# A change to a kernel

A Trainium2 kernel in raw Bass. Each change is traced through the code before it is run; then its result is given, and at the end why.

## The inputs

From the reference program:

~~~python
D_MODEL = 1024
BATCH = 1
SEQ = 256
DEPTH = 2
DEC_BATCH = 8
DEC_SEQ = 8
PAST_LEN = 2048
PAGE_SIZE = 128
N_META = 16
SSD_EXPAND = 2
D_INNER = SSD_EXPAND * D_MODEL
HEAD_DIM = 64
N_HEADS = D_INNER // HEAD_DIM
N_GROUPS = 4
D_STATE = 128
CONV_K = 4
CONV_DIM = D_INNER + 2 * N_GROUPS * D_STATE
CHUNK = 128
POOL_WINDOWS = (2, 4, 8, 16)
N_POOL_GROUPS = 4
POOL_DIM = D_MODEL
POOL_GROUP_DIM = POOL_DIM // N_POOL_GROUPS
MAX_WIN = 16
D_FF = ((8 * D_MODEL // 3 + 127) // 128) * 128
IN_COLS = D_INNER + CONV_DIM + N_HEADS + POOL_DIM + 2 * D_MODEL
EPS = 1e-6
kernel_name = 'hybrid_ssd_pool_macaron_decode_step'
~~~

The reference program's inputs, by name, type and shape:

~~~text
x_prompt: float32 [1, 256, 1024]
x_sample: float32 [8, 8, 1024]
state_ssm: float32 [2, 8, 32, 64, 128]
state_conv: float32 [2, 8, 3, 3072]
state_pool: float32 [2, 8, 15, 1024]
meta_tokens: float32 [16, 1024]
ln_ffn1_pre: float32 [2, 1024]
ln_ffn1_post: float32 [2, 1024]
ffn1_w_in: float32 [2, 1024, 5632]
ffn1_w_out: float32 [2, 2816, 1024]
ln_mix_pre: float32 [2, 1024]
ln_mix_post: float32 [2, 1024]
w_in: float32 [2, 1024, 8224]
conv_w: float32 [2, 4, 3072]
conv_b: float32 [2, 3072]
dt_bias: float32 [2, 32]
a_log: float32 [2, 32]
d_skip: float32 [2, 32]
ssd_norm: float32 [2, 2048]
w_ssd_branch: float32 [2, 2048, 1024]
pool_w: float32 [2, 4, 256, 256]
pool_scale: float32 [2, 1024]
w_pool_branch: float32 [2, 1024, 1024]
w_out: float32 [2, 1024, 1024]
ln_ffn2_pre: float32 [2, 1024]
ln_ffn2_post: float32 [2, 1024]
ffn2_w_in: float32 [2, 1024, 5632]
ffn2_w_out: float32 [2, 2816, 1024]
~~~

## The kernel

This version passes the check below. Parts that the changes do not touch are left out, as marked.

~~~python
from contextlib import ExitStack
import concourse.bass as bass
from concourse import mybir
from concourse.alu_op_type import AluOpType as ALU
ACT = mybir.ActivationFunctionType
F32 = mybir.dt.float32
F32R = mybir.dt.float32r
P = 128
D_MODEL, D_FF, D_INNER, DEPTH = 1024, 2816, 2048, 2
N_HEADS, HEAD_DIM, N_GROUPS, D_STATE = 32, 64, 4, 128
SEQS, STEPS, N_META, SEQ = 8, 8, 16, 256
CONV_K, MAX_WIN = 4, 16
EPS = 1e-6
KD, KF, KI = D_MODEL // P, D_FF // P, D_INNER // P
SAMPLE = SEQS * STEPS
T = SAMPLE + N_META + SEQ
CHUNKS = [(0, SAMPLE + N_META), (SAMPLE + N_META, P), (SAMPLE + N_META + P, P)]
NXBC = KI + 2 * N_GROUPS
HIST = CONV_K - 1
CSTRIDE = STEPS + HIST
CW = SEQS * CSTRIDE + HIST + N_META + SEQ
CP = SEQS * CSTRIDE
PHIST = MAX_WIN - 1
PSTRIDE = STEPS + PHIST
PW = SEQS * PSTRIDE + PHIST + N_META + SEQ
PP = SEQS * PSTRIDE
CKEEP = HIST * (SEQS + 1)
PKEEP = PHIST * (SEQS + 1)
UT = 8
RING = 4
# ... lines 31 to 37 left out
G_CW = G_CB + NXBC
G_DTB = G_CW + CONV_K * NXBC
G_AL = G_DTB + N_HEADS
NPAR = G_AL + N_HEADS
C_ID = 0
C_TRI1 = C_ID + P
# ... lines 44 to 50 left out
C_CNT = C_BLK + SEQS
NCON = C_CNT + 4 * PHIST
# ... lines 53 to 74 left out
PHASES = {
    "f1i": (2 * KF, 2 * KF), "f1o": (OUT_UNITS * KD, KD), "dt": (1, 1), "bc": (2 * N_GROUPS, 2 * N_GROUPS),
    "ssd": (2 * KI, 2 * KI), "mix": (4 * KD, 3 * KD), "pw": (len(PW_UNITS), KD),
    "pbr": (2 * KD, 2 * KD), "wo": (KD, KD), "f2i": (2 * KF, 2 * KF), "f2o": (OUT_UNITS * KD, KD),
}
U0, M0 = {}, {}
UNITS = N_M = 0
for _name, (_u, _m) in PHASES.items():
    U0[_name], M0[_name] = UNITS, N_M
    UNITS, N_M = UNITS + _u, N_M + _m
assert N_M == N_G and UNITS % RING == 0
def z_at(t, last):
    return 2 * t + (1 if last else 2)
def slot_of(phase, n):
    return (U0[phase] + n) % RING
TILES_PER_GROUP = KI // N_GROUPS
XS_BANK, Z_BANK = 1, 0
U_BANK, GATE_BANK, SB_BANK = 1, 2, 3
SO = SEQS * P + P
# ... lines 94 to 99 left out
def seqs(ap, stride):
    return ap.rearrange("p (b s) -> p b s", s=stride)
def build(nc, x_in, wts, par_in, con_in, own_dram, cst_in, pst_in, ssm_in, y_out, ssm_out, conv_out, pool_out):
    with ExitStack() as ctx:
        def sb(name, shape, dt=F32):
            return ctx.enter_context(nc.sbuf_tensor(name, shape, dt))
        def sem(name):
            return ctx.enter_context(nc.semaphore(name))
        align = 32
        b_at = -(-nc.sbuf_base // align) * align
        bhi = sb("bhi", [P, KF, T], F32R)
        blo = sb("blo", [P, KF, T], F32R)
        tail_at = [b_at + KI * T * 4, b_at + (KF + KI) * T * 4]
        tail = [nc.alloc_sbuf_tensor_at(f"tail{i}", [P, (KF - KI) * T], F32, offset=o) for i, o in enumerate(tail_at)]
        x = sb("x", [P, KD, T])
        ahi = sb("ahi", [P, KD, T], F32R)
        alo = sb("alo", [P, KD, T], F32R)
        wraw = sb("wraw", [P, RING, UT * P])
        whi = sb("whi", [P, RING, UT * P], F32R)
        wlo = sb("wlo", [P, RING, UT * P], F32R)
        fo = sb("fo", [P, KD, T])
        bc = sb("bc", [P, 2 * N_GROUPS, T])
        par = sb("par", [P, DEPTH, NPAR])
        con = sb("con", [P, NCON])
        maskr = sb("maskr", [P, 2 * P], F32R)
        identr = sb("identr", [P, P], F32R)
        halfr = sb("halfr", [HEAD_DIM, 2 * P], F32R)
        eps = sb("eps", [P, 2])
        acc = sb("acc", [P, T])
        rpre = sb("rpre", [P, T])
        rpost = sb("rpost", [P, T])
        t_a = sb("t_a", [P, RING, T])
        t_b = sb("t_b", [P, RING, T])
        sq = sb("sq", [P, RING, T])
# ... lines 134 to 140 stand in the diff
        dec = sb("dec", [P, 2 * DK + SEQS * N_HEADS])
        rx = sb("rx", [P, 2, T], F32R)
        ztile = sb("ztile", [P, P])
        st = sb("st", [P, SEQS * P])
        pfin = sb("pfin", [P, P])
        eab = sb("eab", [P, 2, T])
# ... lines 147 to 164 left out
        bm = c.take(SEQS, P, rows=SAMPLE)
# ... lines 166 to 171 left out
        xs = t_b[:, 2:4, :]
# ... lines 173 to 176 left out
        ph = c.take(KD, SEQS * PHIST)
# ... lines 178 to 183 left out
        pso = Carve(tail[1][:, :]).take(KD, PKEEP)
        win = [flat(sq)[:, i * PW:(i + 1) * PW] for i in range(2)]
        pooled = bc
# ... lines 187 to 193 stand in the diff
        w_landed = [sem(f"w_landed{i}") for i in range(RING)]
        w_rawfree = sem("w_raw_free")
        w_hi = sem("w_hi_ready")
# ... lines 197 to 204 left out
        val_in = sem("value_ready")
# ... lines 206 to 209 left out
        consts = sem("constants_ready")
        cv_in = sem("conv_sum_ready")
# ... lines 212 to 238 left out
        su_full = sem("sample_update_ready")
        so_done = sem("new_states_ready")
        so_free = sem("new_states_stored")
# ... lines 242 to 248 stand in the diff
        def cc(c, n=P, rows=P):
            return con[0:rows, c:c + n]
        def tri(c):
            return (C_TRI0 if c == 0 else C_TRI1)
# ... lines 253 to 262 stand in the diff
            with sp_.Fori(0, DEPTH) as L:
                sp_.wait_ge(s_hfree, L + 1)
                sp_.dma_start(cst[:, :, :], cst_in[L, :, :, :]).then_inc(s_hist, 16)
                with sp_.Fori(0, UNITS // RING) as i:
                    for s in range(RING):
                        unit(L * UNITS + RING * i + s, s)
            for s in range(AHEAD):
                sp_.wait_ge(w_rawfree, DEPTH * UNITS + s + 1)
                sp_.dma_start(wraw[:, s, :], wts[s, :, :]).then_inc(w_landed[s], 16)
        @block.gpsimd
        def _(pool):
            pool.sem_inc(w_rawfree, RING)
            def lo(u, s):
# ... lines 276 to 278 left out
                pool.sem_inc(w_rawfree, 1)
# ... lines 280 to 298 left out
            def ssd_step(L, t, q, last):
                u = U0["ssd"] + 2 * t
                if not last:
                    lo(L * UNITS + u + 1 + AHEAD, slot_of("ssd", 2 * q + 1 + AHEAD))
                pool.wait_ge(dec_done, L + 1)
                pool.wait_ge(st_landed, 16 * (L * KI + t) + 16)
                pool.wait_ge(so_free, 16 * (L * KI + t) + 16)
                ds_ = dec[:, 2 * DK:].rearrange("p (b h) -> p b h", b=SEQS)[:, :, bass.ds(2 * t, 2)]
                pool.tensor_tensor(so[:, 0:SEQS * P].rearrange("p (b h d) -> p b h d", b=SEQS, h=2),
                                   st[:, :].rearrange("p (b h d) -> p b h d", b=SEQS, h=2), rep(ds_, HEAD_DIM, 3), ALU.mult).then_inc(st_dec, 1)
# ... lines 309 to 314 stand in the diff
                sum_x(L, U0["dt"], 1, S_X1)
                run(L, U0["dt"] + 2, U0["ssd"] + 1)
                with pool.Fori(0, N_GROUPS - 1) as g:
                    for j in range(TILES_PER_GROUP):
                        ssd_step(L, TILES_PER_GROUP * g + j, j % 2, False)
                for j in range(TILES_PER_GROUP):
                    ssd_step(L, KI - TILES_PER_GROUP + j, j % 2, j == TILES_PER_GROUP - 1)
                run(L, U0["mix"], U0["f2i"])
                sum_x(L, U0["f2i"], 2, S_X2)
                run(L, U0["f2i"] + 2, UNITS)
# ... lines 325 to 334 stand in the diff
            def ahead(L, phase, n, step=0):
                slot = slot_of(phase, n + AHEAD)
                u = L * UNITS + step + (U0[phase] + n + AHEAD)
# ... lines 338 to 345 left out
            def split_x(L, gain, n, v0, phase):
                ahead(L, phase, 0)
                for k in range(KD):
                    act.wait_ge(val_in, L * N_VAL + v0 + k + 1)
                    act.activation(ahi[:, k, :], x[:, k, :], ACT.Copy, scale=par[:, L, gain + k:gain + k + 1]).then_inc(hi_done, 1)
# ... lines 351 to 355 left out
            def ffn_in(L, ph_, v0):
                m0 = M0[ph_]
                def group(i, first):
                    for q in range(2):
# ... lines 360 to 365 left out
                        act.wait_ge(val_in, L * N_VAL + v0 + 2 * i + q + 1)
                        act.activation(bhi[:, 2 * i + q, :], t_b[:, 2 * q + 1, :], ACT.Copy).then_inc(hi_done, 1)
# ... lines 368 to 370 left out
            def out_squares(L, ph_, units):
                with act.Fori(0, KD // RING) as i:
                    for j in range(RING):
                        for s in range(units):
# ... lines 375 to 388 stand in the diff
                ins.then_inc(rx_done, 1)
            def exp_l(L, t):
                act.wait_ge(l_full, L * KI + t + 1)
# ... lines 392 to 396 left out
            def ssd_step(L, t, q, last):
                if not last:
                    head_rows(L, t + 1)
# ... lines 400 to 407 stand in the diff
                act.activation(t_b[:, 0, :], t_b[:, 1, :], ACT.Silu).then_inc(gate_done, 1)
                act.wait_ge(val_in, L * N_VAL + V_Y + t + 1)
                act.activation(bhi[:, t, :], t_a[:, 3, :], ACT.Copy, scale=par[:, L, bass.ds(G_SSD + t, 1)]).then_inc(hi_done, 1)
                act.activation(sq[:, 0, :], t_a[:, 3, :], ACT.Square).then_inc(sq_done, 1)
                if not last:
                    act.wait_ge(st_dec, L * KI + t + 1)
                    load_states(L, t + 1)
                act.wait_ge(so_done, L * KI + t + 1)
                act.dma_start(ssm_out[L * KI + t, :, :], so).then_inc(so_free, 16)
            def load_states(L, t):
                act.dma_start(st[:, :], ssm_in[L * KI + t, :, :]).then_inc(st_landed, 16)
            def evict_bt(L, g):
                act.wait_ge(bt_full, L * N_GROUPS + g + 1)
                act.activation(bt[:, g, :, :].rearrange("p c n -> p (c n)"), kb[g % 2][:, 0:3 * P], ACT.Copy).then_inc(bt_free, 1)
# ... lines 422 to 425 left out
            with act.Fori(0, DEPTH) as L:
# ... lines 427 to 434 left out
                for c in range(2 * N_GROUPS):
                    ahead(L, "dt", c + 2)
                    if c == 1:
                        act.activation(ea[:, :], par[:, L, G_AL:G_AL + N_HEADS], ACT.Exp)
# ... lines 439 to 441 left out
                        act.wait_ge(dt_a, L * 2 + 2)
                        act.activation(sp[:, 4, :], sp[:, 3, :], ACT.Ln).then_inc(dt_b, 1)
# ... lines 444 to 455 stand in the diff
                exp_l(L, 0)
                exp_e(0)
                with act.Fori(0, N_GROUPS - 1) as g:
                    for j in range(TILES_PER_GROUP):
                        ssd_step(L, TILES_PER_GROUP * g + j, j % 2, False)
                for j in range(TILES_PER_GROUP):
                    ssd_step(L, KI - TILES_PER_GROUP + j, j % 2, j == TILES_PER_GROUP - 1)
                act.dma_start(ph, pst_in[L, :, :, :]).then_inc(s_ph, 16)
                def gate(m, first):
# ... lines 465 to 469 left out
                    act.wait_ge(g_out, L * N_G + M0["mix"] + 3 * m + 2 + RING)
# ... lines 471 to 477 left out
                act.wait_ge(g_full, L * N_G + M0["pw"])
                for k in range(KD):
                    act.wait_ge(val_in, L * N_VAL + V_U + k + 1)
                    act.activation(bhi[:, k, :], pooled[:, k, :], ACT.Copy).then_inc(hi_done, 1)
                g = 0
                for n, groups in enumerate(PW_UNITS):
                    ahead(L, "pw", n)
                    for m in range(2 * g, 2 * (g + groups)):
                        act.wait_ge(g_full, L * N_G + M0["pw"] + m + 1)
                        act.activation(bhi[:, KD + m, :], gb[m % RING][:, 0:T], ACT.Copy,
                                       scale=par[:, L, G_PS + m:G_PS + m + 1]).then_inc(hi_done, 1)
                    g += groups
                with act.Fori(0, KD // 2) as i:
                    for j in range(2):
                        ahead(L, "pbr", 2 * j, RING * i)
                        act.wait_ge(g_out, L * N_G + M0["pbr"] + RING * i + 2 * j + 1 + RING)
                        act.activation(t_b[:, 2 * j, :], t_a[:, 2 * j, :], ACT.Sigmoid).then_inc(gate_done, 1)
                        ahead(L, "pbr", 2 * j + 1, RING * i)
                        act.wait_ge(val_in, L * N_VAL + V_MG + 2 * i + j + 1)
                        act.activation(bhi[:, 2 * i + j, :], t_b[:, 2 * j + 1, :], ACT.Copy).then_inc(hi_done, 1)
# ... lines 498 to 504 left out
            for half in range(2):
                act.wait_ge(val_in, DEPTH * N_VAL + KD // 2 * (half + 1))
# ... lines 507 to 520 stand in the diff
            dve.memset(ztile[:, :], 0.0)
# ... lines 522 to 529 stand in the diff
                dve.wait_ge(sd_done, L * N_STAT + n + 1)
                dve.reciprocal(dst[:, :], kb[0][:, 0:T])
                dve.drain()
            def clear_acc():
                dve.memset(acc[:, :], 0.0)
                dve.drain()
            def split_tile(L, k, gain, h0):
                dve.wait_ge(hi_done, L * N_HI + h0 + k + 1)
                dve.scalar_tensor_tensor(alo[:, k, :], x[:, k, :], pcol(L, gain + k), ahi[:, k, :].bitcast(F32),
# ... lines 539 to 551 stand in the diff
                with dve.Fori(0, KF // 2) as i:
                    for q in range(2):
                        for part in range(2):
# ... lines 555 to 557 left out
                        dve.drain()
                        dve.wait_ge(gate_done, L * N_GATE + gt0 + 2 * i + q + 1)
                        dve.tensor_tensor(t_b[:, 2 * q + 1, :], t_a[:, 2 * q + 1, :], t_b[:, 2 * q, :], ALU.mult).then_inc(val_in, 1)
# ... lines 561 to 563 left out
            def out_tiles(L, ph_, s0):
                clear_acc()
                with dve.Fori(0, KD // RING) as i:
                    for j in range(RING):
                        dve.wait_ge(g_full, L * N_G + M0[ph_] + RING * i + j + 1)
                        dve.tensor_copy(fo[:, RING * i + j, :], gb[j][:, 0:T]).then_inc(g_out, 1)
# ... lines 570 to 585 stand in the diff
                for k in range(1, CONV_K):
                    dve.drain()
                    ins = dve.scalar_tensor_tensor(cv[:, :], xp[:, k:k + n], pcol(L, G_CW + CONV_K * c + k), cv[:, :], ALU.mult, ALU.add)
                ins.then_inc(cv_in, 1)
            def group(g):
                dve.tensor_copy(bcur[:, :, :], bt[:, g, :, :])
                dve.tensor_tensor(bm[:, :, :], rep(bt[0:SAMPLE, g, 0, :], SEQS, 1), rep(con[0:SAMPLE, C_BLK:C_BLK + SEQS], P, 2), ALU.mult)
            def heads(ap, at=2):
                return rep(ap, HEAD_DIM, 3)
# ... lines 595 to 600 left out
            def times_dt(L, t):
                dve.wait_ge(xt_full, L * KI + t + 1)
                xt = kb[0][:, 0:3 * P].rearrange("p (c h d) -> p c h d", c=3, h=2)
                v = [b[:, :, :].rearrange("p c (h d) -> p c h d", h=2) for b in (xdt, xdec)]
                dve.tensor_tensor(v[0], xt, heads(dt[:, :, bass.ds(2 * t, 2)]), ALU.mult)
# ... lines 606 to 615 stand in the diff
                for c, dst in ((1, pst[:, 1, :]), (2, pfin[:, :])):
                    for h in range(2):
                        cols = slice(h * HEAD_DIM, (h + 1) * HEAD_DIM)
                        ins = dve.scalar_tensor_tensor(dst[:, cols], pst[:, c - 1, cols], dec[:, bass.ds(DK + c * N_HEADS + 2 * t + h, 1)],
                                                       kb[1][:, c * P + h * HEAD_DIM:c * P + (h + 1) * HEAD_DIM], ALU.mult, ALU.add)
                    if c == 1:
                        dve.drain()
                ins.then_inc(p_done, 1)
                z = M0["ssd"] + z_at(t, last)
                dve.wait_ge(g_full, L * N_G + z + 1)
                dve.tensor_tensor(t_b[:, 1, :], gb[Z_BANK][:, 0:T], rpre[:, :], ALU.mult).then_inc(g_out, 1)
                if not last:
                    times_l(L, t + 1, g_next)
                dve.wait_ge(e_exp, kt + 1)
                dve.wait_ge(y_full, kt + 1)
                dve.tensor_tensor(t_a[:, 0, :], kb[1][:, 0:T], eab[:, q, :], ALU.mult)
                dve.drain()
                dve.tensor_tensor(t_a[:, 1, :], kb[0][:, 0:T], t_a[:, 0, :], ALU.add).then_inc(y_read, 1)
                dve.drain()
                dve.scalar_tensor_tensor(t_a[:, 2, :], xs[:, q, :], pcol(L, G_D + t), t_a[:, 1, :], ALU.mult, ALU.add)
                dve.drain()
                dve.wait_ge(gate_done, L * N_GATE + KF + t + 1)
                dve.tensor_tensor(t_a[:, 3, :], t_a[:, 2, :], t_b[:, 0, :], ALU.mult).then_inc(val_in, 1)
                if not last:
                    times_dt(L, t + 1)
                dve.wait_ge(st_dec, kt + 1)
                dve.wait_ge(su_full, kt + 1)
                for b in range(2):
                    cols = slice(b * 4 * P, (b + 1) * 4 * P)
                    dve.tensor_tensor(so[:, cols], so[:, cols], kb[2 + b][:, :], ALU.add)
                dve.tensor_copy(so[:, SEQS * P:SO], pfin[:, :]).then_inc(so_done, 1)
                dve.wait_ge(hi_done, L * N_HI + H_Y + t + 1)
                dve.wait_ge(sq_done, L * N_SQ + S_Y + t + 1)
                dve.tensor_tensor(acc[:, :], acc[:, :], sq[:, 0, :], ALU.add)
                dve.scalar_tensor_tensor(blo[:, t, :], t_a[:, 3, :], pcol(L, G_SSD + t), bhi[:, t, :].bitcast(F32),
                                         ALU.mult, ALU.subtract).then_inc(b_done, 1)
                dve.drain()
            with dve.Fori(0, DEPTH) as L:
                for k in range(KD):
                    split_tile(L, k, G_F1A, 0)
# ... lines 656 to 661 left out
                dve.wait_ge(g_full, L * N_G + M0["dt"] + 1)
                dve.tensor_tensor(t_a[:, 0, :], gb[0][:, 0:T], rpre[:, :], ALU.mult).then_inc(g_out, 1)
                dve.drain()
                dve.sem_inc(dt_raw, 1)
                def dt_1():
                    dve.wait_ge(dt_full, L + 1)
                    for c in range(3):
                        cols = slice(c * N_HEADS, (c + 1) * N_HEADS)
                        dve.tensor_tensor(sp[:, 0, cols], kb[1][:, c * P:c * P + N_HEADS], par[:, L, G_DTB:G_DTB + N_HEADS], ALU.add)
                    dve.drain()
                    dve.scalar_tensor_tensor(sp[:, 1, :], sp[:, 0, :], -1.0, sp[:, 0, :], ALU.mult, ALU.max).then_inc(dt_a, 1)
                def dt_2():
                    dve.wait_ge(dt_b, L * N_PBT + 1)
                    dve.tensor_scalar(sp[:, 3, :], sp[:, 2, :], 1.0, None, ALU.add).then_inc(dt_a, 1)
                    dve.drain()
                    dve.tensor_scalar(sp[:, 5, :], sp[:, 3, :], -1.0, 1e-30, ALU.add, ALU.add)
                    dve.drain()
                    dve.reciprocal(sp[:, 1, :], sp[:, 5, :])
                    dve.drain()
                def dt_3():
                    dve.wait_ge(dt_b, L * N_PBT + 2)
                    dve.tensor_scalar(sp[:, 5, :], sp[:, 4, :], 1e-30, None, ALU.add)
                    dve.drain()
                    dve.tensor_tensor(sp[:, 1, :], sp[:, 1, :], sp[:, 5, :], ALU.mult)
                    dve.drain()
                    dve.tensor_tensor(sp[:, 1, :], sp[:, 1, :], sp[:, 2, :], ALU.mult)
                    dve.drain()
                    dtf = dt[:, :, :].rearrange("p c h -> p (c h)")
                    dve.scalar_tensor_tensor(dtf, sp[:, 0, :], 0.0, sp[:, 1, :], ALU.max, ALU.add)
                    dve.drain()
# ... lines 692 to 694 left out
                def rows():
# ... lines 696 to 699 left out
                    dve.tensor_scalar(lst[64:96, :], cum[64:96, 0:T], -1.0, None, ALU.mult)
                    dve.drain()
                    dve.tensor_tensor(ss[32:64, :], cum[32:64, 0:T], ss[32:64, :].bitcast(F32), ALU.subtract)
# ... lines 703 to 712 stand in the diff
                dve.wait_ge(dec_done, L + 1)
                dve.wait_ge(bt_free, (L + 1) * N_GROUPS)
                clear_acc()
                times_l(L, 0, 0)
                times_dt(L, 0)
                per = TILES_PER_GROUP
                with dve.Fori(0, N_GROUPS - 1) as g:
                    group(g)
# ... lines 721 to 732 stand in the diff
                dve.drain()
                dve.wait_ge(s_ph, 16 * (L + 1))
                dve.wait_ge(so_free, 16 * (L + 1) * KI + 16)
                for k in range(KD):
                    w = k // 2
                    b = up[k % 2]
                    m = M0["mix"] + 3 * k
                    dve.wait_ge(g_full, L * N_G + m + 1)
                    h3 = seqs(b[:, 0:PP], PSTRIDE)
                    dve.tensor_copy(h3[:, :, 0:PHIST], seqs(ph[:, k, :], PHIST))
                    dve.tensor_tensor(h3[:, :, PHIST:PSTRIDE], seqs(gb[U_BANK][:, 0:SAMPLE], STEPS), seqs(rpre[:, 0:SAMPLE], STEPS), ALU.mult)
                    dve.tensor_tensor(b[:, PP + PHIST:PW], gb[U_BANK][:, SAMPLE:T], rpre[:, SAMPLE:T], ALU.mult).then_inc(g_out, 1)
                    dve.drain()
                    dve.tensor_copy(seqs(pso[:, k, 0:SEQS * PHIST], PHIST), h3[:, :, STEPS:PSTRIDE])
                    ins = dve.tensor_copy(pso[:, k, SEQS * PHIST:PKEEP], b[:, PW - PHIST:PW])
# ... lines 748 to 752 left out
                    for lvl in range(w + 1):
                        step = 1 << lvl
                        dst = win[lvl % 2]
                        dve.tensor_tensor(dst[:, done + step:PW], src[:, done + step:PW], src[:, done:PW - step], ALU.add)
                        dve.drain()
                        src, done = dst, done + step
                    p0 = PP + PHIST
                    dve.tensor_tensor(src[:, p0:p0 + PHIST], src[:, p0:p0 + PHIST], cnt[:, w, :], ALU.mult)
                    dve.drain()
                    o = pooled[:, k, :]
                    inv = 1.0 / (1 << (w + 1))
                    dve.scalar_tensor_tensor(seqs(o[:, 0:SAMPLE], STEPS), seqs(src[:, 0:PP], PSTRIDE)[:, :, PHIST:PSTRIDE], inv,
                                             h3[:, :, PHIST:PSTRIDE], ALU.mult, ALU.subtract)
                    dve.scalar_tensor_tensor(o[:, SAMPLE:T], src[:, p0:PW], inv, b[:, p0:PW], ALU.mult, ALU.subtract).then_inc(val_in, 1)
# ... lines 767 to 770 left out
                    dve.drain()
                    dve.wait_ge(gate_done, L * N_GATE + KF + KI + k + 1)
                    dve.tensor_tensor(fo[:, k, :], t_a[:, 1, :], t_b[:, 0, :], ALU.mult)
                    dve.drain()
# ... lines 775 to 777 left out
                dve.sem_inc(s_hfree, 1)
                for m in range(KD):
                    dve.wait_ge(hi_done, L * N_HI + H_PW + m + 1)
                    dve.scalar_tensor_tensor(blo[:, KD + m, :], gb[m % RING][:, 0:T], par[:, L, G_PS + m:G_PS + m + 1],
                                             bhi[:, KD + m, :].bitcast(F32), ALU.mult, ALU.subtract).then_inc(b_done, 1)
                    dve.drain()
                    dve.sem_inc(g_out, 1)
                with dve.Fori(0, KD // 2) as i:
                    for j in range(2):
                        m, r = M0["pbr"] + RING * i + 2 * j, 2 * j
# ... lines 788 to 792 left out
                        dve.drain()
                        dve.tensor_tensor(t_b[:, r + 1, :], t_a[:, r + 1, :], fo[:, 2 * i + j, :], ALU.add).then_inc(val_in, 1)
# ... lines 795 to 803 left out
                out_tiles(L, "f2o", S_F2)
                inverse(L, ST_F2B, rpost)
                update_x(L, G_F2B)
# ... lines 807 to 813 stand in the diff
                for j in range(tiles):
                    w = slice((w0 + j) * P, (w0 + j + 1) * P)
                    xh, xl = hi[:, k0 + j, :], lo[:, k0 + j, :]
                    ins = pe.matmul(gb[bank][:, 0:T], whi[:, slot, w], xh, start=first and j == 0, stop=False)
                    if fresh and j == 0:
                        ins.then_inc(w_free, 1)
                    pe.matmul(gb[bank][:, 0:T], whi[:, slot, w], xl, start=False, stop=False)
                    ins = pe.matmul(gb[bank][:, 0:T], wlo[:, slot, w], xh, start=False, stop=last and j == tiles - 1)
                if last:
                    ins.then_inc(g_full, 1)
            def room(L, m, back=RING):
                pe.wait_ge(g_out, L * N_G + m + 1 + RING - back)
            def from_a(L, u, slot, m, bank):
# ... lines 827 to 832 stand in the diff
                late = 2
# ... lines 834 to 840 stand in the diff
                        j = k - late if s == RING - 1 else k
                        if not 0 <= j < KD:
                            continue
# ... lines 844 to 846 left out
                        w = slice(j * P, (j + 1) * P)
# ... lines 848 to 854 left out
            def ffn(L, p, a0, b0, n, n_in, n_out):
                first_units(L, p + "i", a0, n, n_in)
                with pe.Fori(1, KF // 2) as i:
                    for s in range(RING):
                        from_a(L, U0[p + "i"] + RING * i + s, s, M0[p + "i"] + RING * i + s, s)
                with pe.Fori(0, KD // RING) as i:
                    for j in range(RING):
                        room(L, M0[p + "o"] + RING * i + j)
# ... lines 863 to 869 left out
            def log_l(L, t):
                n0 = CHUNKS[0][1]
                pe.wait_ge(rx_done, L * KI + t + 1)
                for c in (1, 2):
                    c0, n = CHUNKS[c]
                    dst = gb[2][:, (c - 1) * 2 * P:c * 2 * P]
                    pe.matmul(dst, lst[:, c0:c0 + n], rx[:, :, c0:c0 + n], start=True, stop=False)
                    pe.matmul(dst, identr[:, :], rep(maskr[:, 0:P], 2, 1), start=False, stop=True)
                dst = gb[3][0:n0, 0:2 * n0]
                pe.matmul(dst, lst[:, 0:n0], rx[:, :, 0:n0], start=True, stop=False)
                pe.matmul(dst, identr[0:n0, 0:n0], rep(maskr[0:n0, P:P + n0], 2, 1), start=False, stop=True)
                for h in range(2):
                    ins = pe.matmul(gb[3][:, 2 * n0:2 * n0 + T], halfr[:, h * P:(h + 1) * P], rx[0:HEAD_DIM, h, :], start=h == 0, stop=h == 1)
                ins.then_inc(l_full, 1)
            def x_token_major(L, t, q):
                pe.wait_ge(xbc_done, L * NXBC + 2 * N_GROUPS + t + 2)
                for c, (c0, n) in enumerate(CHUNKS):
                    ins = pe.transpose(kb[0][:, c * P:(c + 1) * P], xs[:, q, c0:c0 + P], cc(C_ID))
                ins.then_inc(xt_full, 1)
            def ssd_step(L, t, q, g, first, last):
                kt = L * KI + t
                n0 = CHUNKS[0][1]
                if not last:
                    pe.wait_ge(g_out, L * N_G + M0["ssd"] + 2 * t + 1 + RING)
                    unit(L, U0["ssd"] + 2 * t + 1, slot_of("ssd", 2 * q + 1), XS_BANK, ahi, alo, 0, True, True)
                pe.wait_ge(xd_done, kt + 1)
                if first:
                    pe.wait_ge(b_ready, L * N_GROUPS + g + 1)
                for c, rows in ((0, slice(SAMPLE, n0)), (1, slice(0, P)), (2, slice(0, P))):
                    ins = pe.matmul(kb[1][:, c * P:(c + 1) * P], bcur[rows, c, :], xdec[rows, c, :], start=True, stop=True)
                ins.then_inc(cs_full, 1)
                pe.wait_ge(m_done, kt + 1)
                for h in range(2):
                    ch = slice(h * HEAD_DIM, (h + 1) * HEAD_DIM)
                    for c, (c0, n) in enumerate(CHUNKS):
                        rhs = lx0[0:n0, h, :] if c == 0 else lx[:, ((c - 1) * 2 + h) * P:((c - 1) * 2 + h + 1) * P]
                        pe.matmul(kb[0][ch, c0:c0 + n], xdt[0:n, c, ch], rhs, start=True, stop=True)
                if not last:
                    pe.wait_ge(e_exp, kt + 1)
                    log_l(L, t + 1)
                if last:
                    pe.wait_ge(g_out, L * N_G + M0["ssd"] + 2 * t + 1 + RING)
                unit(L, U0["ssd"] + z_at(t, last), slot_of("ssd", z_at(q + 2, last)), Z_BANK, ahi, alo, 0, True, True)
                pe.wait_ge(p_done, kt + 1)
                pe.wait_ge(st_landed, 16 * (L * KI + t) + 16)
                cg = N_GROUPS + g
                for b in range(SEQS):
                    c = slice(b * STEPS, (b + 1) * STEPS)
                    pe.matmul(kb[1][:, c], st[:, b * P:(b + 1) * P], bc[:, cg, c], start=True, stop=True)
                pe.matmul(kb[1][:, SAMPLE:n0], ztile[:, :], bc[:, cg, SAMPLE:n0], start=True, stop=True)
                for c in (1, 2):
                    c0, n = CHUNKS[c]
                    ins = pe.matmul(kb[1][:, c0:c0 + n], pst[:, c - 1, :], bc[:, cg, c0:c0 + n], start=True, stop=True)
                ins.then_inc(y_full, 1)
                pe.wait_ge(b_done, L * N_B + KF + t)
                for b in range(SEQS):
                    ins = pe.matmul(kb[2 + b // 4][:, (b % 4) * P:(b % 4 + 1) * P], bm[:, b, :], xdec[0:SAMPLE, 0, :], start=True, stop=True)
                ins.then_inc(su_full, 1)
                if not last:
                    pe.wait_ge(y_read, kt + 1)
                    x_token_major(L, t + 1, 1 - q)
            with pe.Fori(0, DEPTH) as L:
                ffn(L, "f1", 0, 0, 0, ST_F1A, ST_F1B)
                first_units(L, "dt", KD, 1, ST_MA)
                def from_bc(c):
                    from_a(L, U0["bc"] + c, slot_of("bc", c), M0["bc"] + c, (1 + c) % RING)
                def b_token_major(g):
                    pe.wait_ge(xbc_done, L * NXBC + g + 2)
                    if g >= 2:
                        pe.wait_ge(bt_free, L * N_GROUPS + g - 1)
                    for c, (c0, n) in enumerate(CHUNKS):
                        ins = pe.transpose(kb[g % 2][:, c * P:(c + 1) * P], bc[:, g, c0:c0 + P], cc(C_ID))
                    ins.then_inc(bt_full, 1)
                for c in range(N_GROUPS - 1, N_GROUPS + 2):
                    from_bc(c)
                    if c == N_GROUPS - 1:
                        pe.wait_ge(dt_raw, L + 1)
                        for k, (c0, n) in enumerate(CHUNKS):
                            ins = pe.transpose(kb[1][:, k * P:(k + 1) * P], t_a[:, 0, c0:c0 + P], cc(C_ID))
# ... lines 949 to 952 left out
                for c, (c0, n) in enumerate(CHUNKS):
                    pe.matmul(kb[2][:, c0:c0 + n], a4[0:n, c, :, :].rearrange("p r h -> p (r h)"), cc(tri(c), n, n), start=True, stop=True)
                    pe.matmul(kb[3][:, c * N_HEADS:(c + 1) * N_HEADS], cc(C_LAT0 if c == 0 else C_LAT1, P, n), a4[0:n, c, 0, :], start=True, stop=True)
                    pe.matmul(kb[3][:, DK + c * N_HEADS:DK + (c + 1) * N_HEADS], cc(C_META if c == 0 else C_ONE, P, n), a4[0:n, c, 0, :], start=True, stop=True)
                for b in range(SEQS):
                    ins = pe.matmul(kb[3][:, 2 * DK + b * N_HEADS:2 * DK + (b + 1) * N_HEADS], con[0:SAMPLE, C_BLK + b:C_BLK + b + 1].broadcast_to([SAMPLE, P]),
# ... lines 959 to 963 left out
                from_a(L, U0["ssd"], slot_of("ssd", 0), M0["ssd"], XS_BANK)
# ... lines 965 to 967 left out
                for g in range(N_GROUPS):
                    pe.wait_ge(xbc_done, L * NXBC + N_GROUPS + g + 2)
                    if g < 2:
                        pe.wait_ge(bt_free, L * N_GROUPS + g + 3)
                    for c, (c0, n) in enumerate(CHUNKS):
                        ins = pe.matmul(kb[g][:, c0:c0 + n], bc[:, g, c0:c0 + P], bc[:, N_GROUPS + g, c0:c0 + n], start=True, stop=True)
# ... lines 974 to 977 left out
                per = TILES_PER_GROUP
                with pe.Fori(0, N_GROUPS - 1) as g:
                    for j in range(per):
                        ssd_step(L, per * g + j, j % 2, g, j == 0, False)
                for j in range(per):
                    ssd_step(L, KI - per + j, j % 2, N_GROUPS - 1, j == 0, j == per - 1)
                def mix(k, first):
                    for n, bank in ((0, U_BANK), (1, GATE_BANK)):
                        room(L, M0["mix"] + 3 * k + n, 3)
                        unit(L, U0["mix"] + 4 * k + n, slot_of("mix", n), bank, ahi, alo, 0, True, True)
# ... lines 988 to 990 left out
                    room(L, M0["mix"] + 3 * k + 2, 3)
# ... lines 992 to 997 left out
                for n, groups in enumerate(PW_UNITS):
                    for h in range(groups):
                        pe.wait_ge(b_done, L * N_B + KF + KI + 2 * (g + 1))
                        for mm in range(2):
                            m = 2 * g + mm
                            room(L, M0["pw"] + m)
                            unit(L, U0["pw"] + n, slot_of("pw", n), m % RING, bhi, blo, 2 * g, True, True, 2, 4 * h + 2 * mm, h == mm == 0)
                        g += 1
                with pe.Fori(0, KD // 2) as i:
                    for j in range(2):
                        from_a(L, U0["pbr"] + RING * i + 2 * j, 2 * j, M0["pbr"] + RING * i + 2 * j, 2 * j)
                        room(L, M0["pbr"] + RING * i + 2 * j + 1)
                        pe.wait_ge(b_done, L * N_B + KF + KI + 2 * KD)
                        unit(L, U0["pbr"] + RING * i + 2 * j + 1, 2 * j + 1, 2 * j + 1, bhi, blo, KD, True, True)
                with pe.Fori(0, KD // RING) as i:
                    for s in range(RING):
                        pe.wait_ge(b_done, L * N_B + KF + KI + 3 * KD)
                        room(L, M0["wo"] + RING * i + s)
# ... lines 1016 to 1019 left out
def kernel(**inputs):
# ... lines 1021 to 1027 left out
    wts = np.zeros((DEPTH, UNITS, UT, P, P), np.float32)
    zxbc = np.ascontiguousarray(f["w_in"][:, :, :D_INNER + (KI + 2 * N_GROUPS) * P])
    rest = np.ascontiguousarray(f["w_in"][:, :, D_INNER + NXBC * P + N_HEADS:])
# ... lines 1031 to 1040 left out
    for c in range(2 * N_GROUPS):
        wts[:, U0["bc"] + c] = zx[:, :, 2 * KI + c]
    for t in range(KI):
        wts[:, U0["ssd"] + (2 * t - 1 if t else 0)] = zx[:, :, KI + t]
        wts[:, U0["ssd"] + z_at(t, t == KI - 1)] = zx[:, :, t]
    at = D_INNER + NXBC * P
    wts[:, U0["dt"], :, :, :N_HEADS] = f["w_in"][:, :, at:at + N_HEADS].reshape(DEPTH, KD, P, N_HEADS)
# ... lines 1048 to 1063 left out
    wts = np.ascontiguousarray(wts.transpose(0, 1, 3, 2, 4)).reshape(DEPTH * UNITS, P, UT * P)
    def cols(v, n):
        return v.reshape(DEPTH, n, P).transpose(2, 0, 1)
    def conv_order(v):
        return np.concatenate([v[..., D_INNER:], v[..., :D_INNER]], axis=-1)
    par = np.zeros((P, DEPTH, NPAR), np.float32)
    for at, n in ((G_F1A, "ln_ffn1_pre"), (G_F1B, "ln_ffn1_post"), (G_MA, "ln_mix_pre"), (G_MB, "ln_mix_post"),
                  (G_F2A, "ln_ffn2_pre"), (G_F2B, "ln_ffn2_post"), (G_PS, "pool_scale")):
        par[:, :, at:at + KD] = cols(f[n], KD)
    par[:, :, G_SSD:G_SSD + KI] = cols(f["ssd_norm"], KI)
    par[:, :, G_D:G_D + KI] = cols(np.repeat(f["d_skip"], HEAD_DIM, axis=1), KI)
    par[:, :, G_CB:G_CB + NXBC] = cols(conv_order(f["conv_b"]), NXBC)
    for k in range(CONV_K):
        par[:, :, G_CW + k:G_CW + CONV_K * NXBC:CONV_K] = cols(conv_order(f["conv_w"][:, k]), NXBC)
    par[:, :, G_DTB:G_DTB + N_HEADS] = f["dt_bias"][None]
    par[:, :, G_AL:G_AL + N_HEADS] = f["a_log"][None]
    con = np.zeros((P, NCON), np.float32)
# ... lines 1081 to 1083 left out
    before = ar[:, None] <= ar[None, :]
# ... lines 1085 to 1129 left out
~~~

## The check

Each version is built for the chip and then run in the instruction-level simulator with its race detector on. The run must end, and the outputs must be finite and agree with the reference within bounds. A version can fail by a data race, a semaphore race, a deadlock, NaN or inf, wrong values, a read of memory that it has not written, or a refusal by the build. The simulator fills memory that was never written with NaN and refuses most reads of bytes that still belong to an earlier tile.

## Change 1, to the kernel above

~~~diff
--- before.py
+++ after.py
@@ -134,7 +134,7 @@
         xp = sb("xp", [P, CW])
         cv = sb("cv", [P, CW - HIST])
         cst = sb("cst", [P, NXBC, SEQS * HIST])
-        cso = sb("cso", [P, CKEEP])
+        cso = sb("cso", [P, 2, CKEEP])
         ea = sb("ea", [P, N_HEADS])
         ss = sb("ss", [P, T], F32R)
         lst = sb("lst", [P, T], F32R)
@@ -187,7 +187,8 @@
         own_in = flat(t_a)[:, 0:4 * P]
         gb = [ctx.enter_context(nc.psum_tensor(f"gb{i}", [P, 512], F32)) for i in range(RING)]
         kb = [ctx.enter_context(nc.psum_tensor(f"kb{i}", [P, 512], F32)) for i in range(4)]
-        s_in = sem("inputs_landed")
+        s_x = [sem(f"x_landed{i}") for i in range(2)]
+        s_con = sem("constants_landed")
         s_eps = sem("eps_ready")
         s_hist = sem("histories_landed")
         s_hfree = sem("histories_used")
@@ -242,7 +243,7 @@
         st_landed = sem("states_landed")
         s_ph = sem("pool_history_landed")
         cso_done = sem("conv_rows_staged")
-        cso_free = sem("conv_rows_stored")
+        cso_free = [sem(f"conv_rows_stored{i}") for i in range(2)]
         pso_done = sem("pool_rows_staged")
         pso_free = sem("pool_rows_stored")
         s_out = sem("y_stored")
@@ -253,10 +254,6 @@
         block = ctx.enter_context(nc.Block())
         @block.sync
         def _(sp_):
-            sp_.dma_start(x[:, :, :], x_in).then_inc(s_in, 16)
-            sp_.dma_start(par[:, :, :], par_in).then_inc(s_in, 16)
-            sp_.dma_start(con[:, :], con_in).then_inc(s_in, 16)
-            sp_.dma_start(own_in, own_dram).then_inc(s_in, 16)
             def unit(u, slot):
                 sp_.wait_ge(w_rawfree, u + 1)
                 sp_.dma_start(wraw[:, slot, :], wts[u, :, :]).then_inc(w_landed[slot], 16)
@@ -309,6 +306,10 @@
                 lo(L * UNITS + U0["ssd"] + z_at(t, last) + AHEAD, slot_of("ssd", z_at(q + 2, last) + AHEAD))
             for s in range(AHEAD):
                 lo(s, s)
+            pool.wait_ge(s_con, 32)
+            pool.tensor_copy(maskr[:, :], own_in[:, 0:2 * P])
+            pool.tensor_copy(identr[:, :], cc(C_ID))
+            pool.tensor_copy(halfr[:, :], own_in[0:HEAD_DIM, 2 * P:4 * P]).then_inc(consts, 1)
             with pool.Fori(0, DEPTH) as L:
                 sum_x(L, 0, 0, 0)
                 run(L, 2, U0["dt"])
@@ -325,10 +326,12 @@
         @block.scalar
         def _(act):
             act.sem_inc(xbc_done, 1)
-            act.wait_ge(s_in, 64)
-            act.activation(maskr[:, :], own_in[:, 0:2 * P], ACT.Copy)
-            act.activation(identr[:, :], cc(C_ID), ACT.Copy)
-            act.activation(halfr[:, :], own_in[0:HEAD_DIM, 2 * P:4 * P], ACT.Copy).then_inc(consts, 1)
+            act.dma_start(par[:, :, :], par_in).then_inc(s_x[0], 16)
+            for half in range(2):
+                k = slice(KD // 2 * half, KD // 2 * (half + 1))
+                act.dma_start(x[:, k, :], x_in[:, k, :]).then_inc(s_x[half], 16)
+            act.dma_start(con[:, :], con_in).then_inc(s_con, 16)
+            act.dma_start(own_in, own_dram).then_inc(s_con, 16)
             def split(u, slot):
                 act.wait_ge(w_free, u + 1)
                 act.activation(whi[:, slot, :], wraw[:, slot, :], ACT.Copy).then_inc(w_hi, 1)
@@ -375,14 +378,13 @@
                             ahead(L, ph_, units * j + s, RING * units * i)
                         act.wait_ge(g_out, L * N_G + M0[ph_] + RING * i + j + 1 + RING)
                         act.activation(sq[:, j, :], fo[:, RING * i + j, :], ACT.Square).then_inc(sq_done, 1)
-            def silu_xbc(L, c, dst):
+            def silu_xbc(L, c, dst, side):
+                act.wait_ge(cso_done, L * NXBC + c + 1)
+                act.dma_start(conv_out[L * NXBC + c, :, :], cso[:, side, :]).then_inc(cso_free[side], 16)
                 act.wait_ge(cv_in, L * NXBC + c + 1)
                 bias = par[:, L, bass.ds(G_CB + c, 1)]
                 act.activation(seqs(dst[:, 0:SAMPLE], STEPS), seqs(cv[:, 0:CP], CSTRIDE)[:, :, 0:STEPS], ACT.Silu, bias=bias)
                 act.activation(dst[:, SAMPLE:T], cv[:, CP:CW - HIST], ACT.Silu, bias=bias).then_inc(xbc_done, 1)
-            def store_conv_rows(L, c):
-                act.wait_ge(cso_done, L * NXBC + c + 1)
-                act.dma_start(conv_out[L * NXBC + c, :, :], cso[:, :]).then_inc(cso_free, 16)
             def head_rows(L, t):
                 for h in range(2):
                     ins = act.activation(rx[:, h, :], ss[:, :].bitcast(F32), ACT.Copy, scale=con[:, bass.ds(C_SEL + 2 * t + h, 1)])
@@ -400,8 +402,7 @@
                     ahead(L, "ssd", 1 + 2 * q, 2 * t - 2 * q)
                     exp_l(L, t + 1)
                     exp_e(1 - q)
-                    silu_xbc(L, 2 * N_GROUPS + t + 1, xs[:, 1 - q, :])
-                    store_conv_rows(L, 2 * N_GROUPS + t + 1)
+                    silu_xbc(L, 2 * N_GROUPS + t + 1, xs[:, 1 - q, :], 1 - q)
                 z = z_at(t, last)
                 ahead(L, "ssd", z_at(q, last), 2 * t - 2 * q)
                 act.wait_ge(g_out, L * N_G + M0["ssd"] + z + 1 + RING)
@@ -444,12 +445,10 @@
                     if c == 2 * N_GROUPS - 1:
                         act.wait_ge(cum_full, L + 1)
                         act.activation(dec[:, :], kb[3][:, 0:2 * DK + SEQS * N_HEADS], ACT.Exp).then_inc(dec_done, 1)
-                    silu_xbc(L, c, bc[:, c, :])
-                    store_conv_rows(L, c)
+                    silu_xbc(L, c, bc[:, c, :], c % 2)
                     if c >= N_GROUPS:
                         evict_bt(L, c - N_GROUPS)
-                silu_xbc(L, 2 * N_GROUPS, xs[:, 0, :])
-                store_conv_rows(L, 2 * N_GROUPS)
+                silu_xbc(L, 2 * N_GROUPS, xs[:, 0, :], 0)
                 act.wait_ge(ss_done, L + 1)
                 load_states(L, 0)
                 head_rows(L, 0)
@@ -507,14 +506,16 @@
                 k = slice(KD // 2 * half, KD // 2 * (half + 1))
                 act.dma_start(y_out[:, k, :], x[:, k, :]).then_inc(s_out, 16)
             act.wait_ge(s_out, 32)
-            act.wait_ge(cso_free, 16 * (DEPTH * NXBC + 1))
+            for side in range(2):
+                act.wait_ge(cso_free[side], 16 * (DEPTH * NXBC // 2 + 1))
             act.wait_ge(pso_free, 16 * DEPTH)
             act.wait_ge(so_free, 16 * (DEPTH * KI + 1))
         @block.vector
         def _(dve):
             dve.sem_inc(g_out, RING)
             dve.sem_inc(s_hfree, 1)
-            dve.sem_inc(cso_free, 16)
+            for side in range(2):
+                dve.sem_inc(cso_free[side], 16)
             dve.sem_inc(so_free, 16)
             dve.memset(eps[:, 0:1], EPS)
             dve.memset(eps[:, 1:2], 4 * EPS).then_inc(s_eps, 1)
@@ -522,8 +523,9 @@
             dve.memset(xp[:, :], 0.0)
             dve.memset(ss[:, :].bitcast(F32), 1.0)
             dve.memset(lst[:, :].bitcast(F32), 1.0).then_inc(consts, 1)
-            dve.wait_ge(s_in, 64)
-            dve.sem_inc(val_in, KD)
+            for half in range(2):
+                dve.wait_ge(s_x[half], 16 * (2 - half))
+                dve.sem_inc(val_in, KD // 2)
             def pcol(L, c):
                 return par[:, L, bass.ds(c, 1)]
             def inverse(L, n, dst):
@@ -539,13 +541,13 @@
                                          ALU.mult, ALU.subtract).then_inc(a_done, 1)
             def update_x(L, gain, nxt=None):
                 lag = 2
-                for s in range(KD + (lag + 1 if nxt else 1)):
+                for s in range(KD + (lag if nxt else 1)):
                     if s < KD:
                         dve.scalar_tensor_tensor(t_a[:, s % RING, :], fo[:, s, :], pcol(L, gain + s), rpost[:, :], ALU.mult, ALU.mult)
                     if 1 <= s <= KD:
                         dve.tensor_tensor(x[:, s - 1, :], x[:, s - 1, :], t_a[:, (s - 1) % RING, :], ALU.add).then_inc(val_in, 1)
-                    if nxt and s > lag:
-                        split_tile(L, s - lag - 1, *nxt)
+                    if nxt and s >= lag:
+                        split_tile(L, s - lag, *nxt)
                     dve.drain()
             def ffn_in(L, ph_, h0, gt0):
                 m0 = M0[ph_]
@@ -570,16 +572,16 @@
                         dve.wait_ge(sq_done, L * N_SQ + s0 + RING * i + j + 1)
                         dve.tensor_tensor(acc[:, :], acc[:, :], sq[:, j, :], ALU.add).then_inc(sum_done, 1)
                         dve.drain()
-            def conv(L, c, m, bank):
+            def conv(L, c, m, bank, pair, side):
                 dve.wait_ge(g_full, L * N_G + m + 1)
-                dve.wait_ge(cso_free, 16 * (L * NXBC + c + 1))
+                dve.wait_ge(cso_free[side], L * (NXBC // 2 * 16) + pair * 16 + 16)
                 h3 = seqs(xp[:, 0:CP], CSTRIDE)
                 dve.tensor_copy(h3[:, :, 0:HIST], seqs(cst[:, c, :], HIST))
                 dve.tensor_tensor(h3[:, :, HIST:CSTRIDE], seqs(gb[bank][:, 0:SAMPLE], STEPS), seqs(rpre[:, 0:SAMPLE], STEPS), ALU.mult)
                 dve.tensor_tensor(xp[:, CP + HIST:CW], gb[bank][:, SAMPLE:T], rpre[:, SAMPLE:T], ALU.mult).then_inc(g_out, 1)
                 dve.drain()
-                dve.tensor_copy(seqs(cso[:, 0:SEQS * HIST], HIST), h3[:, :, STEPS:CSTRIDE])
-                dve.tensor_copy(cso[:, SEQS * HIST:CKEEP], xp[:, CW - HIST:CW]).then_inc(cso_done, 1)
+                dve.tensor_copy(seqs(cso[:, side, 0:SEQS * HIST], HIST), h3[:, :, STEPS:CSTRIDE])
+                dve.tensor_copy(cso[:, side, SEQS * HIST:CKEEP], xp[:, CW - HIST:CW]).then_inc(cso_done, 1)
                 n = CW - HIST
                 dve.wait_ge(xbc_done, L * NXBC + c + 1)
                 dve.tensor_scalar(cv[:, :], xp[:, 0:n], pcol(L, G_CW + CONV_K * c), None, ALU.mult)
@@ -606,10 +608,10 @@
                 dve.drain()
                 de = dec[:, 0:DK].rearrange("p (c h) -> p c h", c=3)[:, :, bass.ds(2 * t, 2)]
                 dve.tensor_tensor(v[1], v[0], heads(de), ALU.mult).then_inc(xd_done, 1)
-            def ssd_step(L, t, q, g, g_next, last):
+            def ssd_step(L, t, q, g, g_next, pair, last):
                 kt = L * KI + t
                 if not last:
-                    conv(L, 2 * N_GROUPS + t + 1, M0["ssd"] + 2 * t + 1, XS_BANK)
+                    conv(L, 2 * N_GROUPS + t + 1, M0["ssd"] + 2 * t + 1, XS_BANK, pair, 1 - q)
                 dve.wait_ge(cs_full, kt + 1)
                 dve.tensor_copy(pst[:, 0, :], kb[1][:, 0:P])
                 dve.drain()
@@ -703,10 +705,11 @@
                     dve.tensor_tensor(lst[96:128, :], lst[96:128, :].bitcast(F32), cum[96:128, 0:T], ALU.subtract).then_inc(ss_done, 1)
                 between = {0: dt_1, 1: dt_2, 2: dt_3, N_GROUPS + 2: rows}
                 for c in range(2 * N_GROUPS):
-                    conv(L, c, M0["bc"] + c, (1 + c) % RING)
+                    conv(L, c, M0["bc"] + c, (1 + c) % RING, c // 2, c % 2)
                     if c in between:
                         between[c]()
-                conv(L, 2 * N_GROUPS, M0["ssd"], XS_BANK)
+                    dve.drain()
+                conv(L, 2 * N_GROUPS, M0["ssd"], XS_BANK, N_GROUPS, 0)
                 for g in range(N_GROUPS):
                     dve.wait_ge(cb_full, L * N_GROUPS + g + 1)
                     dve.tensor_copy(cb[:, g, :], kb[g][:, 0:T]).then_inc(cb_free, 1)
@@ -721,12 +724,12 @@
                     dve.drain()
                     dve.sem_inc(b_ready, 1)
                     for j in range(per):
-                        ssd_step(L, per * g + j, j % 2, g, g + (j + 1) // per, False)
+                        ssd_step(L, per * g + j, j % 2, g, g + (j + 1) // per, per // 2 * g + N_GROUPS + (j + 1) // 2, False)
                 group(N_GROUPS - 1)
                 dve.drain()
                 dve.sem_inc(b_ready, 1)
                 for j in range(per):
-                    ssd_step(L, KI - per + j, j % 2, N_GROUPS - 1, N_GROUPS - 1, j == per - 1)
+                    ssd_step(L, KI - per + j, j % 2, N_GROUPS - 1, N_GROUPS - 1, (KI - per) // 2 + N_GROUPS + (j + 1) // 2, j == per - 1)
                 cnt = con[:, C_CNT:C_CNT + 4 * PHIST].rearrange("p (w c) -> p w c", w=4)
                 for i in range(2):
                     dve.memset(up[i][:, PP:PP + PHIST], 0.0)
@@ -807,7 +810,6 @@
         @block.tensor
         def _(pe):
             pe.sem_inc(w_free, RING - 1)
-            pe.wait_ge(consts, 2)
             def unit(L, u, slot, bank, hi, lo, k0, first, last, tiles=UT, w0=0, fresh=True):
                 if fresh:
                     pe.wait_ge(w_lo, L * UNITS + u + 1)
@@ -827,6 +829,7 @@
                 room(L, m)
                 unit(L, u, slot, bank, ahi, alo, 0, True, True)
             def mean(L, n):
+                pe.wait_ge(consts, 2)
                 pe.matmul(kb[0][:, 0:T], cc(C_ONE), acc[:, :], start=True, stop=True).then_inc(stat_full, 1)
             def first_units(L, phase, a0, n, stat):
                 u, m = U0[phase], M0[phase]
@@ -834,7 +837,7 @@
                 for k in range(KD + late):
                     if k < KD:
                         pe.wait_ge(a_done, L * N_A + a0 + k + 1)
-                    if k == KD - 1:
+                    if k == KD - 2:
                         pe.wait_ge(x_sum, L * N_XSUM + (n + 1) * (KD - 1))
                         mean(L, stat)
                     for s in range(RING):
~~~

### Trace

1. Hunks in order.
- `cso` becomes [P, 2, CKEEP].
- `s_in` is replaced by `s_x[0..1]` and `s_con`.
- `cso_free` becomes two semaphores.
- SP loses the four input DMAs.
- Pool waits `s_con` 32, then writes `maskr`, `identr`, `halfr` and increments `consts`.
- ACT issues the loads of `par`, `x` (two halves), `con`, `own_in`.
- `silu_xbc` stores `cso[:, side, :]` first; `store_conv_rows` goes; three call sites pass `side`.
- The final ACT waits are per side; DVE seeds each side with 16.
- DVE start waits `s_x[half]` and increments `val_in` by 4 twice.
- `update_x` runs `split_tile` one step earlier.
- `conv` takes `pair`, `side`, and DVE `ssd_step` takes `pair`; a `dve.drain()` is added per bc conv.
- PE's `wait_ge(consts, 2)` moves into `mean`; `mean` is issued at `k == KD - 2`.

2. Input semaphores. `s_x[0]` gets `par` and x tiles 0..3: total 32. `s_x[1]` gets tiles 4..7: 16. `dve.wait_ge(s_x[half], 16 * (2 - half))` is 32, then 16, both full totals. `s_con` gets two DMAs and Pool waits 32, the total. The Trainium skill, DMA: Bandwidth & Descriptors, warns of partial counts when two DMAs share a semaphore; no wait here is partial. `val_in` still reaches 8. `split_x` waits `val_in >= k + 1`, so k = 0..3 lies behind 32 on `s_x[0]` (covering `par`), k = 4..7 behind `s_x[1]`.

3. Can ACT's DMA issue block anything? The five DMAs have no waits. SP starts weights behind `w_rawfree`, seeded by Pool. Pool's `lo(s, s)` prelude needs ACT splits, which come after the DMA issues. Pool then waits `s_con`, already issued. No cycle.

4. Pool `sum_x(L, 0, 0, 0)`: its body is left out. The number `L * N_SQ` waits and the sq tiles suggest it is fed by ACT; nothing printed shows Pool using `s_in`.

5. Pool copies into F32R tiles. These are engine copies, all SBUF, none in PSUM, so GpSimd may touch them. The three copies write different tensors and read only DMA-written bytes, ordered by `s_con >= 32`. Whether the builder accepts an F32R output on Pool is not printed, and the Trainium skill does not say.

6. Readers of `con` after the change. PE `mean` reads `cc(C_ONE)` right after `pe.wait_ge(consts, 2)`; `consts` is one from DVE's `lst` memset and one from Pool's last copy, which follows `s_con >= 32`. All later PE readers (the transposes among them) follow the first `mean`; so does `log_l`, which reads `maskr`, `identr` and `halfr`. ACT and DVE readers of `con` lie behind PE results such as `g_full` of later phases, hence behind `mean`.

7. `own_in = flat(t_a)[:, 0:4 * P]`: 512 floats with T = 64 + 16 + 256 = 336, so it covers `t_a[:, 0, :]` and `t_a[:, 1, 0:176]`. Question: can DVE overwrite `t_a` before Pool reads it, or before the DMA lands? Before, PE waited `consts` at its start, so every `g_full` implied it. Now the wait sits in `mean` at k = 6 of `first_units`. With `late = 2`, slots 0..2 have j = k and finish at k = 7, slot 3 at k = 9. The first `g_full` therefore comes at k = 7, after the wait at k = 6. DVE's first `t_a` write is in `ffn_in` (lines 555 to 557, left out), a product with a PSUM group, and `inverse` for `rpre` waits `sd_done`, which follows `stat_full` from `mean`. The DVE write is behind `consts >= 2`.

8. The `consts` increment sits on the third Pool copy only. The `maskr` copy reads `own_in[:, 0:256]`. The Trainium skill, GPSIMD Engine Reference, states that an instruction completes when all eight cores are done and each core takes instructions in turn, idle cores included; completion of the third copy thus follows each core's share of the first two.

9. `mean` at k = 6. It waits `x_sum >= L * N_XSUM + (n + 1) * 7`, unchanged in value. Does `x_sum` depend on PE work at k = 6 or 7? It comes from Pool's `sum_x`, fed by x tiles, and the units of `first_units` were already loaded at k = 0..2. PE waits earlier for the same event, whose producers need `val_in` from DVE. DVE's `split_tile` waits `hi_done` from ACT only. `kb[0]` is written one step sooner; the previous reader of `kb[0]`, `inverse` for `rpost`, precedes `update_x` and so `a_done`, on which PE waited at k = 0.

10. `update_x` with `nxt`: s runs 0..9. At step s, x tile s−1 is updated with `val_in`; `split_tile(s − 2)` reads x tile s−2, written at step s−1 and followed by `dve.drain()`. s = 2 splits tile 0; s = 9 splits tile 7, written at s = 8. It waits `hi_done` for tile k, which ACT gives after `val_in` for tile k, already issued. Eight splits, as before. `alo` and `ahi` reuse is unchanged: `g_full` of the out phase follows their last readers.

11. `cso` slots. NXBC = 24, 12 stores per side per layer. Conv c uses side c % 2 and needs `pair = c // 2`. bc loop: direct. c = 8: pair 4, side 0. In `ssd_step`, c = 9 + t, t = 4g + j, side 1 − q. j = 0: c = 9 + 4g, pair 2g + 4, side 1. j = 1: c = 10 + 4g, pair 2g + 5, side 0. j = 3: c = 12 + 4g, pair 2g + 6, side 0. Last group: t = 12, c = 21, pair 6 + 4 + 0 = 10; t = 14, c = 23, pair 6 + 4 + 1 = 11, side 1. All equal c // 2. ACT passes c % 2, 0 and 1 − q: the same sides.

12. Wait values: `L * 192 + 16 * pair + 16`. L = 0, pair 0: 16, the seed. Pair 1: 32, the seed plus the store of c − 2. L = 1, pair 0: 208 = 16 + 12·16. A side's next store needs `cso_done` of a conv that waited for the previous store, so one DMA per semaphore is in flight. Final: 16·(24 + 1) = 400 = 16 + 24·16.

13. The store moved ahead of the Silu. `cso_done` for c is incremented before DVE's `wait_ge(xbc_done, ...c + 1)` and before `cv_in`, so ACT waits in DVE's order. The increment rides the second `cso` copy, and the two copies follow `dve.drain()` on `xp`.

14. What did the old `cso_free` wait order? Conv c waited on the store of c−1, issued after Silu c−1, which implied `cv_in` and so the end of DVE's reads of `xp`. Now conv c+1 writes `xp` after DVE's own reads, a write after read on one engine. In the bc loop the new drain closes it, also before c = 8. Between c = 8 and c = 9 lie `clear_acc`'s drain and the drain after `group`; each `ssd_step` ends in `dve.drain()`. `cv` stays guarded by `xbc_done`, and `gb[bank]` by `g_full`/`g_out`.

15. Space: `cso` grows by 27·4 = 108 bytes per partition, and three semaphores are added.

16. Weighing. Counts match, no cycle appears, and the lost orderings are replaced. The riskiest new accesses are the `xp` rewrite, closed by the added `dve.drain()`, and the `own_in`/`t_a` alias, closed by `pe.wait_ge(consts, 2)` in `mean` ahead of the first `g_full`. The residual risk is a refusal of Pool's F32R writes. The forecast is a pass.

Verdict before the run: it passes the check (chance of passing: 77 in 100).

### Result

The version passed the check.

## Why change 1 passed

A near version failed with a data race:

~~~text
RaceCondition: Single-core race (core 0)
WRITE(xp) without proper synchronization with prior op READ(xp) which is DVE instruction #197, but this WRITE is only synchronized with DVE instructions through #196.
Prior Instruction I-3617 : DVE TensorScalarPtr out=[dt.float32@cv_set:[[360, 128], [1, 360]]] in=[dt.float32@xp_set+3:[[363, 128], [1, 360]], dt.float32@par_set:R[DVE_tmp_3622][[544, 128], [1, 1]], dt.float32@cv_set:[[360, 128], [1, 360]]] op0=AluOpType.mult reverse0=False op1=AluOpType.add reverse1=False apply_transpose=False is_tensor_scalar_addr=False is_scalar_tensor_tensor=True is_tensor_tensor_scan=False negate_second_output=False  update:S[conv_sum_ready]++1
[cut]
~~~

From that version to this one:

~~~diff
--- before.py
+++ after.py
@@ -709,4 +709,5 @@
                     if c in between:
                         between[c]()
+                    dve.drain()
                 conv(L, 2 * N_GROUPS, M0["ssd"], XS_BANK, N_GROUPS, 0)
                 for g in range(N_GROUPS):
~~~

The weak place is `xp`, the single staging buffer of `conv`. Each call ends with `dve.scalar_tensor_tensor(cv[:, :], xp[:, k:k + n], ...)` and the next begins by writing `h3`, a view of `xp`. The old wait on `cso_free` covered this: the store of conv c−1 was issued behind its Silu, which waited on `cv_in`. With two `cso` sides, conv c waits only for the store of c−2, issued ahead of the Silu, so that wait no longer follows conv c−1's reads.

The deciding rule comes from the message: for the race detector, a Vector write needs a wait or drain after an earlier Vector read of the same bytes; queue order does not count. The near version lacked the `dve.drain()` that ends each trip of the bc loop. The message names I-3617, the tap reading `xp_set+3` over 360 columns (`CW - HIST`, 363 − 3) and incrementing `conv_sum_ready`. The write is cut; likely it is the next conv's `tensor_copy` into `h3[:, :, 0:HIST]`. c = 0 calls `dt_1`, which drains; likely c = 3, with no `between` entry, is the first gap.

Inside `ssd_step` the closing `dve.drain()` protects `xp`. The Trainium skill, VectorE: DVE Perf Modes, measures only read-after-write between consecutive Vector instructions; harm on a chip here is not run.

The trace in hindsight. Step 14 decided it: it saw that the per-side `cso_free` wait lost the ordering on `xp` and closed it with the new drain, the line the near version lacked. Among the steps that rested on left-out lines or a guess: 3 and 9 (the bodies of `lo` and `sum_x`), 4 (a guess that ACT feeds `sum_x`), 7 (the first `t_a` write in `ffn_in`, the link from `stat_full` to `sd_done`, the inner lines of `first_units`). The result settles the doubt of steps 5 and 16: the build accepts Pool copies into F32R tiles. It says nothing of the chip.

To carry over. When double-buffering loosens a semaphore wait, list every other buffer that the old wait also ordered. A single buffer that Vector reads last in one call and writes first in the next still needs a drain or a wait between the two for the race detector.
